# A change to a kernel

A Trainium2 kernel in raw Bass. Each change is traced through the code before it is run; then its result is given, and at the end why.

## The inputs

From the reference program:

~~~python
D_MODEL = 2048
BATCH = 1
SEQ = 256
DEPTH = 1
CHUNK = 64
EPS = 1e-6
MIX_WIDTH = D_MODEL
SSD_HEAD_DIM = 64
SSD_INNER = MIX_WIDTH // 2
SSD_HEADS = SSD_INNER // SSD_HEAD_DIM
SSD_GROUPS = 2
SSD_STATE = 128
SSD_CONV = 4
SSD_CONV_DIM = SSD_INNER + 2 * SSD_GROUPS * SSD_STATE
FOX_HEAD_DIM = 64
FOX_INNER = MIX_WIDTH - SSD_INNER
FOX_HEADS = FOX_INNER // FOX_HEAD_DIM
Q_BLOCK = 128
PEER_HEADS = 8
PEER_N_KEYS = 128
PEER_N_EXPERTS = PEER_N_KEYS * PEER_N_KEYS
PEER_KEY_DIM = 256
PEER_TOPK = 16
PEER_TOKEN_BLOCK = 128
IN_SPLITS = (SSD_INNER, SSD_CONV_DIM, SSD_HEADS, FOX_INNER, FOX_INNER, FOX_INNER, FOX_HEADS)
IN_PROJ_DIM = sum(IN_SPLITS)
N_MEM = 256
HEAD_DIM = 128
N_ATTN_HEADS = 8
ATTN_WIDTH = N_ATTN_HEADS * HEAD_DIM
CONV_CH = D_MODEL // 2
MIX_WIDTH_2 = ATTN_WIDTH + CONV_CH
IN_WIDTH = 3 * ATTN_WIDTH + 2 * CONV_CH
CONV_K = 31
MOBA_BLOCK = 256
MOBA_TOPK = 3
Q_CHUNK = 64
N_BUCKETS = 32
MAX_DISTANCE = 2048
N_CROSS_HEADS = 4
CROSS_HEAD_DIM = 128
def setup_inputs(seed=0):
    out = dict(first_inputs(seed))
    for name, value in second_inputs(seed + 1).items():
        if name != "x":
            out[name + "_2"] = value
    return out
def setup_inputs(seed=0):
    import zlib
    import numpy as np
    out = dict(_drawn_inputs(seed))
    spreads = {}
    factors = {'g_mix_2': 5.426,
     'conv_b_2': 3.152,
     'conv_ln_g_2': 5.822,
     'conv_ln_b_2': 6.466,
     'g_cross_2': 8.0,
     'g_mem_2': 8.0,
     'g_mlp_2': 9.465,
     'g_final_2': 7.911}
    for name, (base, spread) in spreads.items():
        noise = np.random.default_rng([zlib.crc32(name.encode()), seed]).standard_normal(out[name].shape)
        drawn = base * np.exp(spread * noise) if base else spread * noise
        out[name] = __import__('jax').numpy.asarray(drawn.astype(out[name].dtype))
    for name, factor in factors.items():
        out[name] = (out[name] * factor).astype(out[name].dtype)
    return out
~~~

## The kernel

This version passes the check below. Parts that the changes do not touch are left out, as marked.

~~~python
import numpy as np
import concourse.bass as bass
from concourse import mybir
from concourse.alu_op_type import AluOpType as ALU
from contextlib import ExitStack
F32 = mybir.dt.float32
F32R = mybir.dt.float32r
U32 = mybir.dt.uint32
ACT = mybir.ActivationFunctionType
AX = mybir.AxisListType
P = 128
D = 2048
T = 256
TT = T // P
KT = D // P
# ... lines 16 to 23 left out
PICKS = PEER_HEADS * TOPK
MIDDLE = TOPK + 7 * 8
PAIRS = MIDDLE + 8
SETS = [(0, 32), (32, 16)]
G = GJ = sum(n for _, n in SETS)
SET_DMAS = sum(P // n for _, n in SETS)
TD = T - G
# ... lines 31 to 45 left out
UNIT0, ROUND0 = {}, {}
_u = _g = 0
for _name, _kind, _n in STREAM:
    UNIT0[_name], ROUND0[_name] = _u, _g
# ... lines 50 to 69 left out
        self.eng, self.sem, self.n, self.loops = eng, sem, 0, []
# ... lines 71 to 92 left out
def build(nc, x_in, mem_in, stream, cols_in, consts_in, rows_in, wide_in, wdtf_in, keys_in,
          rel_in, onehot_in, u_rows, v_rows, out):
    ctx = ExitStack()
    with ctx:
        base = [-(-nc.sbuf_base // 32) * 32]
        def at(name, shape, dt, offset):
            return nc.alloc_sbuf_tensor_at(name, shape, dt, offset=offset)
# ... lines 100 to 106 left out
        def sem(name):
            return ctx.enter_context(nc.semaphore(name))
# ... lines 109 to 113 left out
        a1_both = sb("a1_both", [P, KT, 2, T], F32R)
        a1 = [a1_both[:, :, h, :] for h in range(2)]
# ... lines 116 to 120 left out
        work_at = base[0]
# ... lines 122 to 132 left out
        stat = sb("stat", [P, 16])
        pick_idx = sb("pick_idx", [G, PICKS], U32)
        pick_f = sb("pick_f", [G, PICKS])
        row_idx = sb("row_idx", [P, GJ], U32)
        row_gate = sb("row_gate", [P, GJ])
        row_dot = sb("row_dot", [P, GJ])
        row_rs = sb("row_rs", [P, len(SETS)])
# ... lines 140 to 147 left out
        def C(name, a=0, b=None):
            lo, hi = CONSTS[name]
            return consts[:, lo + a:(hi if b is None else lo + b)]
        def col(name, i):
            return cols[:, COLS[name][0] + i:COLS[name][0] + i + 1]
        inT = at("inT", [P, 20, T], F32, work_at)
        qk_pad = at("qk_pad", [P, 4, 4, T], F32, work_at + 20480)
        v1 = at("v1", [P, TT, 1024], F32, work_at + 36864)
        token = at("token", [P, T], F32, wdtf_at)
        rms = at("rms", [P, 2, T], F32, work_at + 45056)
        wd = [at("wd_hi", [P, KT, 32], F32R, work_at + 20480), at("wd_lo", [P, KT, 32], F32R, work_at + 22528)]
        dtf = at("dtf", [32, T], F32, work_at + 24576)
        junk_first = at("junk_first", [P, D], F32, work_at + 8192)
# ... lines 161 to 165 left out
        fox_p = at("fox_p", [P, 4, 384], F32, work_at + 8192)
        fox_t = at("fox_t", [P, 2, 384], F32, work_at + 14336)
        moba_t = at("moba_t", [P, ATTN_HEADS, 384], F32, work_at + 16384)
        moba_p = at("moba_p", [P, 3, 384], F32, work_at + 28672)
        cross_p = at("cross_p", [P, 2, 512], F32, work_at + 16384)
        cross_t = at("cross_t", [P, 2, 512], F32, work_at + 20480)
        act0 = at("act0", [P, KT, T], F32, work_at)
# ... lines 173 to 180 stand in the diff
        top_i = [at(f"top_i{tt}", [P, 16, TOPK], U32, o + 1024) for tt, o in enumerate((pk, wdtf_at))]
        top_x = at("top_x", [P, 16, TOPK], U32, pk + 2048)
        sc = at("sc", [P, TT, PEER_HEADS, TOPK], F32, pk + 3072)
        pos = [at(f"pos{tt}", [P, PEER_HEADS, TOPK], U32, pk + o) for tt, o in enumerate((4096, 12928))]
        posab = at("posab", [P, 2, PICKS], U32, pk + 4608)
# ... lines 186 to 188 left out
        picked = at("picked", [P, TT, 3, PICKS], F32, pk + 6656)
        pickT = at("pickT", [P, 3, T], F32, pk + 9728)
# ... lines 191 to 194 left out
        s_sb = [at("s_sb0", [P, 16, P], F32, a2_at + 24576), at("s_sb1", [P, 16, P], F32, work_at + 16384)]
        stage = at("stage", [P, 2, PEER_KEYS, TBLOCK], F32, a2_at + 16384)
        e0_both = at("e0_both", [P, 2, 8192], F32R, a2_at + 16384)
        act1 = at("act1", [P, KT, T], F32, a2_at)
# ... lines 199 to 207 left out
        conv = at("conv", [P, CONV_TILES, T], F32, work_at)
        k2 = at("k2", [P, ATTN_HEADS, T], F32, work_at + 8192)
        v2 = at("v2", [P, TT, 1024], F32, work_at + 8192)
        ln_buf = at("ln_buf", [P, 2, T], F32, wdtf_at)
        accT = at("accT", [P, KT, T], F32, x_at)
        got = at("got", [P, 2, D], F32, work_at)
        xw = at("xw", [P, D], F32, work_at)
        wide2 = at("wide2", [P, D], F32, work_at + 8192)
        rows_at = work_at + 16384 + 4 * TBLOCKS * 4 * TBLOCK * 4
# ... lines 217 to 226 left out
        bank = [psum(f"bank{i}") for i in range(8)]
# ... lines 228 to 232 left out
        bank_free = sem("bank_free")
# ... lines 234 to 296 left out
        s_keys = sem("s_keys")
        sk_done = sem("sk_done")
        sk_copied = sem("sk_copied")
        sm_dve = sem("sm_dve")
        sm_act = sem("sm_act")
# ... lines 302 to 307 stand in the diff
        g_write = [sem(f"g_write{i}") for i in range(2)]
        g_early = sem("g_early")
        g_full = [sem(f"g_full{i}") for i in range(4)]
        s_xd = sem("s_xd")
        idx_done = sem("idx_done")
        s_idx = sem("s_idx")
        s_rows = [sem(f"s_rows{i}") for i in range(len(SETS))]
# ... lines 315 to 354 left out
        xw_d = nc.dram_tensor("xw_scratch", (G, D), F32, kind="Internal").ap()
# ... lines 356 to 358 left out
        NQ = {n: i for i, n in enumerate(NORMS)}
        SQ = {n: i for i, n in enumerate(n for n in NORMS if n not in ("ln2", "final"))}
        OUT1_FREE, DOWN_FREE = 4 * ROUND0["out1"] + 4, 4 * ROUND0[f"down{FF_ROUNDS - 1}"] + 4
        BUILDS = ["ln1", "ln2"] + [f"u{r}" for r in range(2, PEER_ROUNDS)] + ["gmem", "gmix", "gcross", "gmlp"]
        BUILDS += [f"up{r}" for r in range(FF_ROUNDS)]
        BQ = {n: 16 * i for i, n in enumerate(BUILDS)}
        TRQ = {n: 16 * i for i, n in enumerate(n for n in BUILDS if n[0] != "u")}
        RING = {n: 2 if n == "gmem" else 4 for n in NORMS + ["gmix"]}
        BUILT = {n: a2 if n in ("gmix", "gcross") else a1 for n in NORMS + ["gmix"]}
        RU, RB, RT = 32, 24, 16
        EB = 32
        GROUPS = TD // 4
# ... lines 371 to 376 stand in the diff
            return e0_both[:, half, k * T:k * T + TD]
        def e1_tile(half, k):
            at0 = k * T if half else E1_HI + k * TD
            return e1_both[:, at0:at0 + TD]
        def e1_pair(k):
            hi = e1_tile(0, k)
            return bass.AP(tensor=hi.tensor, offset=hi.offset,
                           ap=[[E1_SPAN, P], [k * T - E1_HI - k * TD, 2], [1, TD]])
        NEAR0, NEAR1 = UNIT0["u1"], UNIT0["ck"]
# ... lines 386 to 388 left out
        def high(k, near):
            return split[k % NEAR if near else k % RAW]
        def low(k, near):
            return split[NEAR + k % NEAR][:, :] if near else raw_lo[:, k % RAW, :]
# ... lines 393 to 398 left out
        LAY_AT = [SETS[0][1] - 20 + 2 * c for c in range(P // SETS[1][1])]
# ... lines 400 to 408 left out
        def set_of(j):
            return next(i for i, (t0, n) in enumerate(SETS) if t0 <= j < t0 + n)
# ... lines 411 to 432 left out
        KEYS_AT = {2 * h + 3: h for h in range(PEER_HEADS)}
# ... lines 434 to 469 left out
        def _(pool):
# ... lines 471 to 477 left out
            own.do(eng.memset(stat[:, 12:14], -0.5))
            eng.memset(half_pow[:, :], -0.5).then_inc(pow_set, 1)
            def rsqrt(name):
                eng.wait_ge(sq_done, TT * (SQ[name] + 1))
                own.do(eng.tensor_scalar(stat[:, 4:6], stat[:, 0:2], 1.0 / D, EPS, ALU.mult, ALU.add))
                root = eng.tensor_tensor(stat[:, 2:4], stat[:, 4:6], stat[:, 12:14], ALU.pow)
                if name == "gcross":
                    own.do(root)
                    root = eng.tensor_scalar(stat[:, 14:16], stat[:, 2:4], -1.0, None, ALU.mult)
                if name == "gmlp":
                    own.do(root)
                    root = eng.tensor_tensor(stat[:, 14:16], stat[:, 2:4], stat[:, 2:4], ALU.mult)
# ... lines 490 to 505 left out
            eng.tensor_tensor(stat[:, 2:4], stat[:, 4:6], stat[:, 12:14], ALU.pow).then_inc(rs_done, 1)
            eng.wait_ge(mm_done, UNIT0["wq"])
            eng.dma_start(keys[:, :, :], keys_in).then_inc(s_keys, 16)
            eng.wait_ge(resid, 2)
            eng.dma_start(x_d.rearrange("(t p) d -> p t d", p=P), x[:, :, :]).then_inc(s_xd, 16)
            eng.wait_ge(s_xd, 16)
            eng.wait_ge(tr_done, TRQ["ln2"] + 16)
# ... lines 513 to 526 stand in the diff
            def gather(n):
                src = u_rows if n < GJ else v_rows
                eng.indirect_dma_start(got[:, n % 2, :], None, src,
                                       bass.IndirectOffsetOnAxis(ap=row_idx[:, n % GJ:n % GJ + 1], axis=0))\
                    .then_inc(s_got[n % 2], 16)
            for i in range(2):
# ... lines 533 to 538 stand in the diff
                    load_gates(r, g)
            eng.wait_ge(s_idx, 16 * 3 * SET_DMAS)
            eng.wait_ge(mm_done, UNIT0["e1"])
            gather(0)
            gather(1)
            eng.wait_ge(mm_done, UNIT0["u2"])
            def lay_group(i, c):
                t0, n = SETS[i]
                eng.dma_start(set_rows[i][c * n:c * n + n, :], xw_d[t0:t0 + n, :]).then_inc(s_rows[i], 16)
            for c in range(P // SETS[0][1]):
# ... lines 549 to 588 left out
        def _(act):
            eng = nc.scalar
            def hi(landed, k):
                eng.wait_ge(raw_full[k % RAW], landed)
                eng.activation(high(k, is_near(k))[:, :], raw[:, k % RAW, :], ACT.Copy).then_inc(hi_done, 1)
# ... lines 594 to 634 left out
            def square(name, src, tt):
                junk = junk_early if name in ("ln1", "ln2") else junk_cross if name == "gcross" else \
                    set_rows[0] if name == "gmem" else junk_late
                eng.activation(junk[:, :], src[:, tt, :], ACT.Square, accum_out=stat[:, tt:tt + 1]).then_inc(sq_done, 1)
# ... lines 639 to 661 left out
            def head_copy(a, i):
# ... lines 663 to 666 left out
                eng.activation(a["t"][:, i % a["t_slots"], 0:a["width"]], bank[6][:, 0:a["width"]], ACT.Copy).then_inc(at_tc, 1)
# ... lines 668 to 676 left out
            eng.activation(wd[0][:, :, :], wdtf[:, :, :], ACT.Copy).then_inc(wd_done, 1)
# ... lines 678 to 682 left out
            eng.activation(junk_early[:, :], x[:, 1, :], ACT.Square, accum_out=stat[:, 1:2]).then_inc(sq_done, 1)
            hi(16, 1)
            eng.wait_ge(s_sp, 1)
            eng.activation(dtf[:, :], bank[3][0:32, 0:T], ACT.Copy).then_inc(dtf_done, 1)
# ... lines 687 to 696 left out
            def mix_unit(s):
                u = UNIT0["v1"] + s
                eng.wait_ge(mm_done, u + 1)
                if s < 8:
                    if s % 4 == 3:
                        for tt in range(TT):
                            eng.activation(v1[:, tt, (s // 4) * 512:(s // 4) * 512 + 512], bank[2 * (s // 4) + tt][:, :],
                                           ACT.Copy, scale=stat[:, 2 + tt:3 + tt]).then_inc(bank_free, 1)
                ahead(u)
                if 8 <= s < 16:
                    eng.wait_ge(bank_free, 4 * ROUND0["z"] + 4 + s - 7)
# ... lines 708 to 748 left out
            def norm_chunk(c):
                cs = slice(c * 512, c * 512 + 512)
                eng.activation(norm[:, 1, cs], x[:, 1, cs], ACT.Copy, scale=stat[:, 3:4]).then_inc(norm_act, 1)
# ... lines 752 to 759 left out
            for s in range(WQ_STEPS):
                if s in KEYS_AT:
                    h = KEYS_AT[s]
                    eng.wait_ge(sk_done, h + 1)
                    for tt in range(TT):
                        eng.activation(s_sb[tt][:, 2 * h:2 * h + 2, :], bank[4 + h % 4][:, tt * T:tt * T + T]
                                       .rearrange("p (a n) -> p a n", a=2), ACT.Copy).then_inc(sk_copied, 1)
                if s < 16:
                    eng.wait_ge(mm_done, UNIT0["wq"] + s + 1)
                    eng.activation(qT[:, s, :], bank[s % 4][:, 0:T], ACT.Copy).then_inc(bank_free, 1)
                    ahead(UNIT0["wq"] + s)
            def gelu0(g, j):
                eng.activation(act0[:, g * 4 + j, 0:TD], bank[j][:, 0:TD], ACT.Gelu).then_inc(bank_free, 1)
# ... lines 773 to 778 left out
            feature("u0", 16, 0, gelu0, unroll=True, between=gate_exp)
            def evict_group(q):
# ... lines 781 to 783 left out
                eng.wait_ge(g_mm, 4 * q + 4)
                eng.activation(stage[:, half, :, 4 * (q % 4):4 * (q % 4) + 4].rearrange("p n t -> p t n"),
                               bank[4 + q % 4][:, :].rearrange("p (t n) -> p t n", t=4), ACT.Copy).then_inc(g_evict, 1)
                if q % 4 == 3:
                    eng.wait_ge(g_evict, q + 1)
                    eng.dma_start(gates_d[block, :, :], stage[:, half, :, :].rearrange("p n t -> p (n t)"))\
                        .then_inc(g_write[half], 16)
# ... lines 791 to 805 stand in the diff
            def row_gelu():
                for i, (t0, n) in enumerate(SETS):
                    ts = slice(t0, t0 + n)
                    eng.activation(row_dot[:, ts], row_dot[:, ts], ACT.Gelu, scale=row_rs[:, i:i + 1]).then_inc(row_act, 1)
            def cast(r, k):
                eng.wait_ge(g_used, 16 * r + k + 1)
                eng.activation(a2[0][:, k, G:T], tmp[:, k % 4, 0:TD], ACT.Copy).then_inc(act_hi, 1)
            for r in range(2, PEER_ROUNDS):
                for k in range(16):
# ... lines 815 to 818 left out
                    eng.activation(tmp[:, j, 0:TD], bank[j][:, TD:2 * TD], ACT.Copy).then_inc(pair_copied, 1)
                    eng.wait_ge(pair_sum, 16 * (r - 2) + k + 1)
                    eng.activation(tmp[:, j, 0:TD], tmp[:, j, 0:TD], ACT.Gelu).then_inc(tmp_full, 1)
# ... lines 822 to 858 left out
            for j in range(8):
# ... lines 860 to 863 left out
                if j < 4:
                    eng.activation(ckT[:, j, :], bank[(j + 2) % 4][:, 0:T], ACT.Copy).then_inc(bank_free, 1)
                if j == 3:
                    eng.wait_ge(bank_free, 4 * ROUND0["cv"] + 4)
                    eng.sem_inc(bank_free, 2)
                ahead(UNIT0["ck"] + j)
            for tt in range(TT):
                eng.activation(cv[:, tt, :], bank[2 + tt][:, :], ACT.Copy).then_inc(bank_free, 1)
            def mix2_unit(s):
# ... lines 873 to 875 left out
                if s < 16 and s % 2 == 0:
                    eng.activation(val[:, i, :], bank[s % 4][:, 0:T], ACT.Copy).then_inc(bank_free, 1)
# ... lines 878 to 881 left out
                elif s < 32 and s % 2 == 0:
                    eng.activation(q2[:, i, :], bank[s % 4][:, 0:T], ACT.Copy, scale=128 ** -0.5).then_inc(bank_free, 1)
                elif s < 32:
                    eng.activation(k2[:, i, :], bank[s % 4][:, 0:T], ACT.Copy).then_inc(bank_free, 1)
# ... lines 886 to 893 left out
            for s in range(MIX2_STEPS):
                if s == 5:
                    eng.wait_ge(s_relT, 1)
                    eng.activation(relT[:, 0:REL], bank[5][0:ATTN_HEADS, 0:REL], ACT.Copy).then_inc(relT_done, 1)
# ... lines 898 to 914 left out
                for n in (4, 5):
                    for i in range(4 * (n - 4), 4 * (n - 4) + 4) if s == LN_AT + n else ():
                        eng.wait_ge(cn_silu, i + 1)
                        eng.activation(a1[0][:, ATTN_HEADS + i, :], conv[:, i, :], ACT.Copy).then_inc(cn_hi, 1)
# ... lines 919 to 927 left out
            for s in range(CROSS_HEADS):
# ... lines 929 to 933 left out
                eng.activation(cqT[:, s, :], bank[s][:, 0:T], ACT.Copy, scale=128 ** -0.5).then_inc(bank_free, 1)
# ... lines 935 to 949 left out
            def half(r, n0):
                def evict(g, j):
                    eng.wait_ge(tmp_split, lin(n0 + j - 3, (r, RT), (g, 4)))
                    eng.activation(tmp[:, j, :], bank[j][:, T:2 * T], ACT.Copy).then_inc(tmp_full, 1)
# ... lines 954 to 966 left out
            eng.activation(x[:, 1, 1024:2048], x[:, 1, 1024:2048], ACT.Copy, scale=stat[:, 3:4]).then_inc(fin_act, 1)
        @block.vector
        def _(dve):
# ... lines 970 to 1035 left out
            def resid_ready():
                own.do(eng.memset(stat[:, 8:9], 0.0))
                eng.memset(stat[:, 9:10], 0.0).then_inc(resid, 2)
# ... lines 1039 to 1049 left out
            def head_max(a, i):
# ... lines 1051 to 1065 left out
                else:
                    if i == 0:
                        eng.wait_ge(rs_done, NQ["gcross"] + 1)
                    eng.tensor_tensor(amax[:, i % 4, :], amax[:, i % 4, :], stat[:, 14:16], ALU.mult).then_inc(at_max, 1)
# ... lines 1070 to 1143 left out
            eng.memset(stat[:, 10:11], 0.0).then_inc(sp_dve, 1)
# ... lines 1145 to 1147 left out
            def cumulative():
# ... lines 1149 to 1154 left out
                eng.memset(stat[:, 11:12], 0.0).then_inc(cum_dve, 1)
# ... lines 1156 to 1169 left out
            def masked_cb():
# ... lines 1171 to 1175 left out
                eng.memset(stat[:, 11:12], 0.0).then_inc(cbm_done, 1)
# ... lines 1177 to 1203 left out
            for s in range(MIX_STEPS):
                if s == 0:
                    cumulative()
                    eng.wait_ge(bank_free, 4 * ROUND0["v1"] + 4)
# ... lines 1208 to 1255 left out
            def sum_squares(done, out):
                eng.wait_ge(done, 4 * TT)
                own.do(eng.tensor_reduce(stat[:, 0:2], psq[:, 0, :, :], AX.X, ALU.add))
                eng.tensor_scalar(stat[:, 4:6], stat[:, 0:2], 1.0 / D, EPS, ALU.mult, ALU.add).then_inc(out, 1)
            sum_squares(lsq_done, lmean_done)
            def norm_chunk(c):
                cs = slice(c * 512, c * 512 + 512)
                eng.tensor_scalar(norm[:, 0, cs], x[:, 0, cs], stat[:, 2:3], None, ALU.mult).then_inc(norm_dve, 1)
# ... lines 1264 to 1301 left out
            for s in range(2 * PEER_HEADS + 6):
                for k in range(2):
                    one, two = KEYS_AT.get(s - 1 - k), KEYS_AT.get(s - 3 - k)
                    if one is None and two is None:
                        continue
                    if one is not None and k == 0:
                        eng.wait_ge(sk_copied, TT * (one + 1))
# ... lines 1309 to 1315 left out
                if s == 2:
                    eng.wait_ge(s_wide2, 16)
                    eng.tensor_tensor(xw[0:G, :], x[0:G, 0, :], wide2[0:G, :], ALU.mult).then_inc(xw_done, 1)
            own.do(eng.tensor_scalar(slot_x[:, :], C("iota", 0, TOPK), float(PEER_KEYS), None, ALU.mult))
            for tt in range(TT):
# ... lines 1321 to 1330 left out
                own.did(eng.tensor_scalar(upper[:, :], a, float(PEER_KEYS), 8.0 * PEER_KEYS, ALU.is_equal, ALU.mult))
# ... lines 1332 to 1338 left out
                eng.tensor_tensor(sc[:, tt, :, :], sc[:, tt, :, :],
                                  first[:, :].unsqueeze(2).to_broadcast([P, PEER_HEADS, TOPK]),
                                  ALU.subtract).then_inc(sm_dve, 1)
                for half in range(2):
                    if waiting:
                        fill()
                    own.do(eng.tensor_tensor(
                        differ[:, :, :].rearrange("p (h k) a -> p h k a", h=PEER_HEADS),
                        posab[:, half, :].rearrange("p (h k) -> p h k", h=PEER_HEADS).unsqueeze(3)
                        .to_broadcast([P, PEER_HEADS, TOPK, TOPK]),
                        tx[:, :, half, :].unsqueeze(2).to_broadcast([P, PEER_HEADS, TOPK, TOPK]), ALU.bitwise_xor))
                    if waiting:
                        fill()
                    own.do(eng.tensor_reduce(picked[:, tt, half, :], differ[:, :, :], AX.X, ALU.min))
            for tt in range(TT):
# ... lines 1354 to 1356 left out
                eng.tensor_tensor(picked[:, tt, 2, :].rearrange("p (h k) -> p h k", h=PEER_HEADS), sc[:, tt, :, :],
                                  gsum[:, tt, :].unsqueeze(2).to_broadcast([P, PEER_HEADS, TOPK]), ALU.mult)\
# ... lines 1359 to 1361 left out
            own.do(eng.scalar_tensor_tensor(pick_f[:, :], picked[0:G, 0, 0, :], float(PEER_KEYS), picked[0:G, 0, 1, :],
                                            ALU.mult, ALU.add))
            eng.tensor_copy(pick_idx[:, :], pick_f[:, :]).then_inc(idx_done, 1)
            eng.wait_ge(pickT_psum, 1)
            own.did(eng.tensor_copy(pickT[:, 0:2, :].rearrange("p a t -> p (a t)"), bank[6][:, :]))
# ... lines 1367 to 1386 stand in the diff
            def blocks(ap):
                return ap.rearrange("p (b t) -> p b t", t=TBLOCK)
            def weigh(tile, g, j):
                eng.tensor_tensor(blocks(tile), blocks(tile), gates_of(g, j), ALU.mult).then_inc(g_used, 1)
            def gated0(g):
                if g >= 2:
                    eng.wait_ge(g_full[g], 16)
                for j in range(4):
                    weigh(act0[:, 4 * g + j, 0:TD], g, j)
                if g % 2 == 0:
                    eng.wait_ge(g_write[g // 2], 16 * ((TBLOCKS + 1 - g // 2) // 2))
                for n in range(4 * g, 4 * g + 4):
                    eng.wait_ge(g_used, n + 1)
                    own.did(eng.tensor_copy(e0_tile(0, n), act0[:, n, 0:TD]))
                own.wait()
                for n in range(4 * g, 4 * g + 4):
                    eng.tensor_tensor(e0_tile(1, n), act0[:, n, 0:TD], e0_tile(0, n).bitcast(F32), ALU.subtract)\
                        .then_inc(a2_ready, 1)
            def gated1(k):
                if k == 0:
                    eng.wait_ge(s_idx, 16 * 3 * SET_DMAS)
                if k % 4 == 0:
                    eng.wait_ge(g_full[k // 4], 16 * (1 + (k >= 8)))
                weigh(act1[:, k, 0:TD], k // 4, k % 4)
                eng.wait_ge(g_used, 16 + k + 1)
                own.do(eng.tensor_copy(e1_tile(0, k), act1[:, k, 0:TD]))
                eng.tensor_tensor(e1_tile(1, k), act1[:, k, 0:TD], e1_tile(0, k).bitcast(F32), ALU.subtract)\
                    .then_inc(e1_ready, 1)
            def accumulate(r, k):
                eng.wait_ge(mm_done, UNIT0[f"e{r}"] + k + 1)
                acc = accT[:, k, G:T]
                if r == 0:
                    if k == 0:
                        eng.wait_ge(s_xd, 16)
                    own.do(eng.tensor_copy(acc, bank[k % 4][:, 0:TD]))
                else:
                    own.do(eng.tensor_tensor(acc, bank[k % 4][:, 0:TD], acc, ALU.add))
                eng.tensor_tensor(acc, bank[k % 4][:, TD:2 * TD], acc, ALU.add).then_inc(bank_free, 1)
            def pair_add(r, k):
                n, j = 16 * (r - 2) + k + 1, k % 4
                eng.wait_ge(pair_copied, n)
                eng.tensor_tensor(tmp[:, j, 0:TD], tmp[:, j, 0:TD], bank[j][:, 0:TD], ALU.add).then_inc(pair_sum, 1)
# ... lines 1429 to 1440 left out
            def job(n):
                rows_got = got[:, n % 2, :]
                if n == GJ:
                    eng.wait_ge(row_act, len(SETS))
# ... lines 1445 to 1450 left out
                rows_set, g = set_rows[set_of(m)], row_gate[:, m:m + 1]
                if n < GJ:
                    inst = eng.tensor_tensor_reduce(rows_got, rows_got, rows_set[:, :], 1.0, 0.0, ALU.mult, ALU.add, row_dot[:, n:n + 1])
                elif m in [t0 for t0, _ in SETS]:
# ... lines 1455 to 1459 left out
            def sel_add(i):
                t0, n = SETS[i]
                b = bank[(4, 6)[i]][:, 0:KT * n]
                eng.wait_ge(sel_done, i + 1)
                eng.tensor_copy(accT[:, :, t0:t0 + n], b.rearrange("p (k g) -> p k g", g=n)).then_inc(sel_added, 1)
# ... lines 1465 to 1479 left out
                own.do(eng.tensor_scalar(mean4[:, :], mean4[:, :], 1.0 / D, None, ALU.mult))
                own.do(eng.tensor_scalar(mean4[:, 0:2], mean4[:, 0:2], EPS, None, ALU.add))
                eng.scalar_tensor_tensor(mean4[:, 2:4], mean4[:, 0:2], EPS, mean4[:, 2:4], ALU.mult, ALU.add).then_inc(mean_done, 1)
            u1 = UNIT0["u1"]
            eng.wait_ge(g_early, TBLOCKS)
# ... lines 1485 to 1494 stand in the diff
                gated1(k)
            for k in range(16):
                accumulate(1, k)
                ahead(UNIT0["e1"] + k)
            for r in range(2, PEER_ROUNDS):
# ... lines 1500 to 1562 left out
            for s in range(MIX2_STEPS):
                if s >= 2 and s % 2 == 0 and s // 2 - 1 < CONV_TILES:
                    i = s // 2 - 1
                    eng.wait_ge(bank_free, 4 * ROUND0["vg"] + 4 + 2 * i + 2)
# ... lines 1567 to 1591 left out
                for n in (4, 5):
                    for i in range(4 * (n - 4), 4 * (n - 4) + 4) if s == LN_AT + n else ():
                        eng.wait_ge(cn_hi, i + 1)
                        eng.tensor_tensor(a1[1][:, ATTN_HEADS + i, :], conv[:, i, :],
                                          a1[0][:, ATTN_HEADS + i, :].bitcast(F32), ALU.subtract).then_inc(a2_ready, 1)
# ... lines 1597 to 1669 left out
            def scaled_half(tt, half):
                hs = slice(half * 1024, half * 1024 + 1024)
                eng.tensor_scalar(x[:, tt, hs], x[:, tt, hs], stat[:, 2 + tt:3 + tt], None, ALU.mult).then_inc(fin, 1)
# ... lines 1673 to 1686 left out
        def _(pe):
# ... lines 1688 to 1702 left out
            def feature_unit(j, done, act_t, built=None, between=None, c0=0, c1=T, tile=None, ready=None, b=None, near=False,
                             high_first=None):
                hi, lo = high(j, near), low(j, near)
                tile = tile or (lambda half, k: act_t[half][:, k, c0:c1])
                o = bank[j % 4 if b is None else b][:, 0:c1 - c0]
                if high_first is None:
                    high_first = not built and not ready
                call = calls(high_first, KT, between)
                def low_part(kt):
                    last = mm(o, lo[:, kt * P:kt * P + P], tile(0, kt), start=False, stop=kt == KT - 1)
                    if kt == KT - 1:
                        last.then_inc(mm_done, 1)
                    call(True, kt)
                eng.wait_ge(hi_done, done)
                if not high_first:
                    eng.wait_ge(split_done, done)
                for kt in range(KT):
                    if built and kt % 4 == 0:
                        eng.wait_ge(tmp_split, BQ[built] + kt + 4)
                    if ready:
                        ready(kt)
                    ks = slice(kt * P, kt * P + P)
                    mm(o, hi[:, ks], tile(0, kt), start=kt == 0, stop=False)
                    last = mm(o, hi[:, ks], tile(1, kt), start=False, stop=False)
                    if near and kt == KT - 1:
                        last.then_inc(mm_part, 1)
                    call(False, kt)
                    if not high_first:
                        low_part(kt)
                if high_first:
                    eng.wait_ge(split_done, done)
                    for kt in range(KT):
                        low_part(kt)
# ... lines 1736 to 1765 left out
            def part_unit(*args, **kw):
                paired_unit(*args, **kw, near=True)
# ... lines 1768 to 1773 left out
            def row_unit(j, done, banks, act_t, k0, first, end, ready=None, between=None, high_first=True):
                hi, lo = high(j, False), low(j, False)
                call = calls(high_first, 4, between)
                def low_part(k, tt):
                    ts, ns = slice(tt * P, tt * P + P), slice(k * 512, k * 512 + 512)
# ... lines 1779 to 1786 left out
                for k in range(4):
# ... lines 1788 to 1790 left out
                    for tt in range(TT):
                        o = banks[tt][:, :]
                        ts = slice(tt * P, tt * P + P)
# ... lines 1794 to 1885 left out
            for k in range(12):
                eng.wait_ge(bank_free, 4 * ROUND0["xbc"] + k + 1)
# ... lines 1888 to 1890 left out
            def cumulative():
# ... lines 1892 to 1896 left out
                mm(bank[7][0:FOX_HEADS, 64 + P:64 + T], sp[:, 1, 1, 16:32], C("ntri"), start=True, stop=True).then_inc(s_cum, 1)
# ... lines 1898 to 1934 left out
            def mean_square(i):
# ... lines 1936 to 1940 left out
                mm(bank[5][:, 0:T], C("ones"), tmp[:, i % 4, :], start=i % 4 == 0, stop=i % 4 == 3).then_inc(ms_done, 1)
# ... lines 1942 to 1947 left out
            def mix_side(s):
# ... lines 1949 to 1967 left out
                if 0 <= i < FOX_HEADS:
                    eng.wait_ge(bank_free, 4 * ROUND0["qk1"] + 4 + 2 * (i // 2) + 2)
# ... lines 1970 to 1974 left out
            def out1_unit(j):
                c, k = OUT1_ORDER[j]
                if k == 0:
                    eng.wait_ge(bank_free, 4 * ROUND0["out1"] + 2 * c + 2)
# ... lines 1979 to 1982 left out
            def mix_unit(s):
                if s < 8:
                    c = s // 4
                    if s % 4 == 0:
                        eng.wait_ge(bank_free, 4 * ROUND0["v1"] + 2 * c + 2)
                    row_unit(s, UNIT0["v1"] + s + 1, bank[2 * c:2 * c + 2], a1, 4 * (s % 4), s % 4 == 0, s % 4 == 3)
                elif s < 32:
                    eng.wait_ge(bank_free, 4 * ROUND0["z"] + (s - 8) + 1)
# ... lines 1991 to 2009 left out
            for s in range(WQ_STEPS):
                if s in KEYS_AT:
# ... lines 2012 to 2016 left out
                    eng.wait_ge(bank_free, 4 * ROUND0["wq"] + 4 + 2 * h + 2)
# ... lines 2018 to 2023 left out
                if s < 16:
                    eng.wait_ge(bank_free, 4 * ROUND0["wq"] + s + 1)
                    feature_unit(s, UNIT0["wq"] + s + 1, a1, "ln2" if s == 0 else None, rest_turn if s == 0 else None)
            feature("u0", 16, a1, c0=G)
            def picks_turn():
                eng.wait_ge(picks_done, TT)
                for n in range(3):
                    for tt in range(TT):
                        o = bank[6 + n // 2][:, (n % 2) * T + tt * P:(n % 2) * T + tt * P + P]
                        last = eng.transpose(o, picked[:, tt, n, :], C("ident"))
                last.then_inc(pickT_psum, 1)
            def gate_group(q):
                eng.wait_ge(ohb_done, q + 1)
# ... lines 2037 to 2044 stand in the diff
                groups = GATES_UNIT.get(k, [])
                places = GATES_AFTER if k else GATES_AFTER[-len(groups):]
                def between(kt, groups=groups, places=places):
                    if kt in places and places.index(kt) < len(groups):
                        gate_group(groups[places.index(kt)])
# ... lines 2050 to 2056 stand in the diff
                def ready(kt):
                    eng.wait_ge(tmp_split, lin(BQ[name] + kt + 1, (r, RT)))
                return ready
            with eng.Fori(0, PEER_ROUNDS - 3) as r:
                feature("u2", 16, a1_both, r, unit=part_unit, rb=EB, c0=G)
                feature("e2", 16, a2_both, r, unit=part_unit, rb=EB, c0=G, ready=gated_tile("u2", r))
            def sel_rows(i, h):
                t0, n = SETS[i]
                if h == 0:
                    eng.wait_ge(got_used, GJ + t0 + n)
                for kt in range(8 * h, 8 * h + 8):
                    last = mm(bank[(4, 6)[i]][:, kt * n:kt * n + n], set_rows[i][:, kt * P:kt * P + P], C("sel", t0, t0 + n),
# ... lines 2069 to 2071 left out
            for k in range(16):
                if k in (3, 4):
                    sel_rows(0, k - 3)
                eng.wait_ge(bank_free, 4 * ROUND0["u7"] + k + 1)
                part_unit(k, UNIT0["u7"] + k + 1, a1_both, c0=G)
            def acc_turn(c):
                if c > 0:
                    eng.wait_ge(acc_merged, 2 * c)
                eng.wait_ge(bank_free, 4 * ROUND0["e7"] + 4 + 4 * (c + 1))
                for tt in range(TT):
                    for i in range(4):
                        last = eng.transpose(bank[6 + tt][:, i * P:i * P + P], accT[:, 4 * c + i, tt * P:tt * P + P], C("ident"))
                    last.then_inc(acc_turned, 1)
            for j in range(16):
# ... lines 2086 to 2094 left out
                eng.wait_ge(bank_free, 4 * ROUND0["e7"] + j + 1)
# ... lines 2096 to 2099 left out
            for j in range(8):
# ... lines 2101 to 2105 left out
                eng.wait_ge(bank_free, 4 * ROUND0["ck"] + min(j + 3, 4) if j < 4 else 4 * ROUND0["cv"] + 2)
# ... lines 2107 to 2116 left out
            def mix2_side(s):
# ... lines 2118 to 2120 left out
                for i in range(CONV_TILES):
                    if s == CONV_END[i] + 1:
# ... lines 2123 to 2125 left out
                        mm(bank[5][:, 0:T], C("ones"), conv[:, i, :], start=i == 0, stop=i == CONV_TILES - 1).then_inc(mu_done, 1)
                if s == LN_AT + 2:
                    eng.wait_ge(cen_done, 1)
                    for i in range(CONV_TILES):
                        eng.wait_ge(csq_done, i + 1)
                        mm(bank[5][:, 0:T], C("ones"), val[:, i, :], start=i == 0, stop=i == CONV_TILES - 1).then_inc(var_done, 1)
            def mix2_inside(s, place):
                i, h = (s - HEAD2_AT) // 2, OUT2_AT.get(s)
                if place == 0 and (s - HEAD2_AT) % 2 == 0 and 0 <= i < ATTN_HEADS:
                    if i == 0:
                        eng.wait_ge(s_brev, 16)
                    eng.wait_ge(bank_free, 4 * ROUND0["qk2"] + 4 + 2 * i + 2)
# ... lines 2138 to 2140 left out
                if place == 1 and h is not None:
                    if h % 4 == 0:
                        eng.wait_ge(bank_free, 4 * ROUND0["v2"] + 4 + 2 * (h // 4) + 2)
                        eng.wait_ge(at_max, HEAD0["moba"] + ATTN_HEADS)
                    head_out(MOBA, h, lambda i, kb: v2[:, kb, i * P:i * P + P])
            def mix2_unit(s):
                done = UNIT0["vg"] + s + 1
                if s < 32:
                    eng.wait_ge(bank_free, 4 * ROUND0["vg"] + s + 1)
                    feature_unit(s, done, a2, "gmix" if s == 0 else None,
                                 lambda kt: mix2_inside(s, {3: 0, 10: 1}[kt]) if kt in (3, 10) else None)
                elif s < 40:
                    c = (s - 32) // 4
                    if s % 4 == 0:
                        eng.wait_ge(bank_free, 4 * ROUND0["v2"] + 2 * c + 2)
                    row_unit(s, done, bank[2 * c:2 * c + 2], a2, 4 * (s % 4), s % 4 == 0, s % 4 == 3,
                             between=lambda k: mix2_inside(s, k))
                else:
                    c, k = OUT2_ORDER[s - 40]
                    if k == 0:
                        eng.wait_ge(bank_free, 4 * ROUND0["out2"] + 2 * c + 2)
# ... lines 2162 to 2166 left out
                    row_unit(s, done, bank[2 * c:2 * c + 2], a1, 4 * k, k == 0, k == 1, ready=ready,
                             between=lambda n: mix2_inside(s, n))
# ... lines 2169 to 2184 left out
            def last_turn(name, freed):
                def between(kt):
# ... lines 2187 to 2192 left out
            def cross_score(i):
                eng.wait_ge(bank_free, 4 * ROUND0["cq"] + 4 + i + 1)
# ... lines 2195 to 2201 left out
            for s in range(CROSS_HEADS):
# ... lines 2203 to 2206 left out
                eng.wait_ge(bank_free, 4 * ROUND0["cq"] + s + 1)
# ... lines 2208 to 2239 left out
            for j in range(8, 16):
                c = (j // 4) % 2
                if j % 4 == 0:
                    eng.wait_ge(bank_free, 4 * ROUND0[down] + 4 + 2 * c + 2)
# ... lines 2244 to 2247 left out
            for tt in range(TT):
                ts = slice(tt * P, tt * P + P)
# ... lines 2250 to 2279 left out
        np.eye(P, dtype=np.float32), tri, np.ones((P, P), np.float32), -tri, 1 - tri,
        (p + c == P - 1).astype(np.float32), np.zeros((P, P), np.float32), causal,
        np.broadcast_to(np.arange(P, dtype=np.float32), (P, P)),
# ... lines 2283 to 2333 left out
~~~

## The check

Each version is built for the chip and then run in the instruction-level simulator with its race detector on. The run must end, and the outputs must be finite and agree with the reference within bounds. A version can fail by a data race, a semaphore race, a deadlock, NaN or inf, wrong values, a read of memory that it has not written, or a refusal by the build. The simulator fills memory that was never written with NaN and refuses most reads of bytes that still belong to an earlier tile.

## Change 1, to the kernel above

~~~diff
--- before.py
+++ after.py
@@ -173,8 +173,8 @@
         wide = at("wide", [P, D], F32, work_at)
         cand = at("cand", [P, 2, TT, PAIRS], F32, work_at + 24576)
         differ = at("differ", [P, PICKS, TOPK], U32, work_at + 24576)
-        pick_a = at("pick_a", [P, 8, P], F32, work_at + 24576)
-        pick_b = at("pick_b", [P, 8, P], F32, work_at + 28672)
+        pick_a = at("pick_a", [P, 12, P], F32, work_at + 23040)
+        pick_b = at("pick_b", [P, 12, P], F32, work_at + 29184)
         gbuf = at("gbuf", [P, 4, TBLOCKS, 4 * TBLOCK], F32, work_at + 16384)
         pk = work_at + 32768
         top_v = [at(f"top_v{tt}", [P, 16, TOPK], F32, o) for tt, o in enumerate((pk, wdtf_at))]
@@ -302,6 +302,10 @@
         picks_done = sem("picks_done")
         pickT_psum = sem("pickT_psum")
         oha_done = sem("oha_done")
+        places_done = sem("places_done")
+        oha_scaled = sem("oha_scaled")
+        act1_half = sem("act1_half")
+        act1_sum = sem("act1_sum")
         ohb_done = sem("ohb_done")
         g_mm = sem("g_mm")
         g_evict = sem("g_evict")
@@ -371,6 +375,9 @@
         GATES_AFTER = (2, 5, 8, 11, 15)
         GATES_UNIT = {(q + 2) // 5: [n for n in range(GROUPS) if (n + 2) // 5 == (q + 2) // 5] for q in range(GROUPS)}
         LAST_GROUP = max(GATES_UNIT)
+        SCALED_BY_POOL = [q for q in range(1, GROUPS) if (q + 2) % 5 in (0, 2, 4)]
+        POOL_NTH = {q: n for n, q in enumerate(SCALED_BY_POOL)}
+        DVE_NTH = {q: n for n, q in enumerate(q for q in range(GROUPS) if q not in POOL_NTH)}
         def e0_pair(k):
             return e0_both[:, :, k * T:k * T + TD]
         def e0_tile(half, k):
@@ -513,14 +520,11 @@
             eng.dma_start(wide2[0:G, :], wide_in[2:3, :].partition_broadcast(G)).then_inc(s_wide2, 16)
             eng.wait_ge(xw_done, 1)
             eng.dma_start(xw_d, xw[0:G, :]).then_inc(s_xw, 16)
-            eng.wait_ge(idx_done, 1)
-            for i, (t0, n) in enumerate(SETS):
-                ts = slice(t0, t0 + n)
-                for c in range(P // n):
-                    ps, js = slice(c * n, c * n + n), slice(c * n, c * n + n)
-                    eng.dma_start(row_idx[ps, ts], pick_idx[ts, js]).then_inc(s_idx, 16)
-                    eng.dma_start(row_gate[ps, ts], picked[ts, 0, 2, js]).then_inc(s_idx, 16)
-                    eng.dma_start(row_rs[ps, i:i + 1], stat[ts, 2:3]).then_inc(s_idx, 16)
+            for n, q in enumerate(SCALED_BY_POOL):
+                eng.wait_ge(places_done, n + 1)
+                for i in range(4):
+                    one, t = pick_a[:, 4 * (q % 3) + i, :], G + 4 * q + i
+                    eng.tensor_scalar(one, one, pickT[:, 2, t:t + 1], None, ALU.mult).then_inc(oha_scaled, 1)
             def load_gates(r, g):
                 src = gates_d[:, :, (16 * r + 4 * g) * TBLOCK:(16 * r + 4 * g + 4) * TBLOCK]
                 eng.dma_start(gbuf[:, g, :, :], src.rearrange("b p n -> p b n")).then_inc(g_full[g], 16)
@@ -533,6 +537,14 @@
                 eng.wait_ge(g_write[i], 16 * ((TBLOCKS + 1 - i) // 2))
             load_gates(0, 2)
             load_gates(0, 3)
+            eng.wait_ge(idx_done, 1)
+            for i, (t0, n) in enumerate(SETS):
+                ts = slice(t0, t0 + n)
+                for c in range(P // n):
+                    ps, js = slice(c * n, c * n + n), slice(c * n, c * n + n)
+                    eng.dma_start(row_idx[ps, ts], pick_idx[ts, js]).then_inc(s_idx, 16)
+                    eng.dma_start(row_gate[ps, ts], picked[ts, 0, 2, js]).then_inc(s_idx, 16)
+                    eng.dma_start(row_rs[ps, i:i + 1], stat[ts, 2:3]).then_inc(s_idx, 16)
             for r in range(1, 3):
                 for g in range(4):
                     eng.wait_ge(g_used, 16 * (r - 1) + 4 * (g + 1))
@@ -791,15 +803,22 @@
                     eng.activation(gbuf[:, 0:2, block:block + 1, :].rearrange("p g b n -> p (g b) n"),
                                    stage[:, half, 0:8, :].rearrange("p (g n) t -> p g (n t)", g=2), ACT.Copy)\
                         .then_inc(g_early, 1)
+            def gelu1(k):
+                eng.wait_ge(act1_sum, k + 1)
+                eng.activation(act1[:, k, 0:TD], act1[:, k, 0:TD], ACT.Gelu).then_inc(bank_free, 1)
             for k in range(16):
                 u, groups = UNIT0["u1"] + k, GATES_UNIT.get(k, [])
                 for q in groups[:4]:
                     evict_group(q)
                 eng.wait_ge(mm_done, u + 1)
-                eng.activation(act1[:, k, 0:TD], bank[k % 4][:, 0:TD], ACT.Gelu).then_inc(bank_free, 1)
+                eng.activation(act1[:, k, 0:TD], bank[k % 4][:, TD:2 * TD], ACT.Copy).then_inc(act1_half, 1)
                 ahead_near(u)
+                if k >= 2:
+                    gelu1(k - 2)
                 for q in groups[4:]:
                     evict_group(q)
+            gelu1(14)
+            gelu1(15)
             for name in ("e0", "e1"):
                 for k in range(16):
                     ahead_near(UNIT0[name] + k)
@@ -1367,20 +1386,30 @@
             own.did(eng.tensor_copy(pickT[:, 2, :], bank[7][:, 0:T]))
             own.wait()
             def picks(q):
-                if q >= 2:
-                    eng.wait_ge(g_mm, 4 * (q - 1))
-                j = 4 * (q % 2)
-                eng.tensor_tensor(pick_b[:, j:j + 4, :], C("iota").unsqueeze(1).to_broadcast([P, 4, P]),
-                                  pickT[:, 1, G + 4 * q:G + 4 * q + 4].unsqueeze(2).to_broadcast([P, 4, P]),
+                if q >= 3:
+                    eng.wait_ge(g_mm, 4 * (q - 2))
+                j = 4 * (q % 3)
+                iota4 = C("iota").unsqueeze(1).to_broadcast([P, 4, P])
+                ts = slice(G + 4 * q, G + 4 * q + 4)
+                eng.tensor_tensor(pick_b[:, j:j + 4, :], iota4, pickT[:, 1, ts].unsqueeze(2).to_broadcast([P, 4, P]),
                                   ALU.is_equal).then_inc(ohb_done, 1)
+                if q in POOL_NTH:
+                    eng.tensor_tensor(pick_a[:, j:j + 4, :], iota4, pickT[:, 0, ts].unsqueeze(2).to_broadcast([P, 4, P]),
+                                      ALU.is_equal).then_inc(places_done, 1)
+                    return
                 for i in range(4):
                     t = G + 4 * q + i
                     eng.tensor_scalar(pick_a[:, j + i, :], C("iota"), pickT[:, 0, t:t + 1], pickT[:, 2, t:t + 1],
                                       ALU.is_equal, ALU.mult).then_inc(oha_done, 1)
+            def add_half1(k):
+                eng.wait_ge(act1_half, k + 1)
+                eng.tensor_tensor(act1[:, k, 0:TD], act1[:, k, 0:TD], bank[k % 4][:, 0:TD], ALU.add).then_inc(act1_sum, 1)
             for k in range(LAST_GROUP + 1):
                 for n, q in enumerate(GATES_UNIT[k]):
                     if n == min(2, len(GATES_UNIT[k]) - 1):
                         ahead(UNIT0["u1"] + k - 1)
+                        if k >= 2:
+                            add_half1(k - 2)
                     picks(q)
             def gates_of(slot, j):
                 return gbuf[:, bass.ds(slot, 1), :, j * TBLOCK:(j + 1) * TBLOCK].rearrange("p a b t -> p (a b) t")
@@ -1485,10 +1514,13 @@
             gated0(0)
             for k in range(LAST_GROUP, 16):
                 ahead(u1 + k)
+                add_half1(k - 1)
                 if k == LAST_GROUP:
                     gated0(1)
                 if k in (LAST_GROUP + 1, LAST_GROUP + 2):
                     gated0(k - LAST_GROUP + 1)
+            add_half1(15)
+            eng.wait_ge(bank_free, 4 * ROUND0["e0"] + 4)
             for k in range(16):
                 accumulate(0, k)
                 ahead(UNIT0["e0"] + k)
@@ -2037,8 +2069,11 @@
                 if q >= 4:
                     eng.wait_ge(g_evict, q - 3)
                 for i in range(4):
-                    eng.wait_ge(oha_done, 4 * q + i + 1)
-                    j = 4 * (q % 2) + i
+                    if q in POOL_NTH:
+                        eng.wait_ge(oha_scaled, 4 * POOL_NTH[q] + i + 1)
+                    else:
+                        eng.wait_ge(oha_done, 4 * DVE_NTH[q] + i + 1)
+                    j = 4 * (q % 3) + i
                     mm(bank[4 + q % 4][:, i * P:i * P + P], pick_b[:, j, :], pick_a[:, j, :], start=True, stop=True)\
                         .then_inc(g_mm, 1)
             for k in range(16):
@@ -2050,7 +2085,7 @@
                 eng.wait_ge(bank_free, 4 * ROUND0["u1"] + k + 1)
                 if k == 0:
                     picks_turn()
-                feature_unit(k, UNIT0["u1"] + k + 1, a1, between=between, c0=G, near=True)
+                part_unit(k, UNIT0["u1"] + k + 1, a1_both, between=between, c0=G)
             feature("e0", 16, None, unit=part_unit, tile=e0_pair, c1=TD, ready=lambda kt: eng.wait_ge(a2_ready, Z_TILES + kt + 1))
             feature("e1", 16, None, unit=part_unit, tile=e1_pair, c1=TD, ready=lambda kt: eng.wait_ge(e1_ready, kt + 1))
             def gated_tile(name, r):
~~~

### Trace

1. The diff, hunk by hunk.
 - `pick_a`, `pick_b`: 8 to 12 rows, moved to work_at+23040 and work_at+29184.
 - Four new semaphores: `places_done`, `oha_scaled`, `act1_half`, `act1_sum`.
 - `SCALED_BY_POOL`, `POOL_NTH`, `DVE_NTH` number the groups.
 - Pool: the `idx_done` wait and the `s_idx` DMAs move behind `load_gates(0, 3)`. A loop scaling `pick_a` takes their place.
 - ACT: u1 copies bank columns TD:2*TD into `act1` and applies Gelu two units later.
 - DVE: `picks` rotates three slots, and `add_half1` adds bank columns 0:TD.
 - DVE tail: `add_half1(k - 1)`, `add_half1(15)` and a `bank_free` wait before `accumulate`.
 - PE: waits split by group kind, slot `q % 3`, and u1 uses `part_unit` on `a1_both`.

2. Constants. G=48, TD=208, GROUPS=52. Four groups of 4 tokens fill a block, so TBLOCK=16 and TBLOCKS=13. `GATES_UNIT`: unit 0 has q=0..2, unit 1 has 3..7, unit 10 has 48..51. LAST_GROUP=10.

3. Placement. `pick_a` is 12*128*4=6144 bytes: 23040 to 29184. `pick_b` is 29184 to 35328. One gbuf slot is 13*64*4=3328 bytes, so slots 0 and 1 end at 16384+6656=23040. Does the early ACT copy into `gbuf[:, 0:2, ...]` touch `pick_a`? It ends exactly where `pick_a` begins. Slots 2 and 3 (23040 to 29696) do overlap, but `load_gates(0, 2)` follows both full `g_write` waits. Those need every eviction, and each eviction needs `g_mm` 4q+4, so all reads of the picks are over.

4. `pick_b` also runs past pk=32768 by 2560 bytes, over `top_v0` (pk), `top_i0` (pk+1024) and part of `top_x` (pk+2048). The printed last use is `tx` in the bitwise_xor step on DVE, before `picked` is complete. `sc` starts at pk+3072, `picked` at pk+6656, and `pickT` at pk+9728. All printed live ones lie beyond 2560. `s_sb1` ends at 24576 and was consumed by scoring before this. `differ` is DVE's own, finished before the transposes and `own.wait()`. Closed for the printed tensors; the placements in lines 186 to 188 and 191 to 194 are left out.

5. Rotation. `picks(3)` reuses slot 0 after `g_mm` 4, meaning all four matmuls of q=0. `picks(51)` waits 196, meaning groups 0..48 are done, and 48 shares slot 0 with 51. PE reads `4 * (q % 3) + i`, the same slot. The Pool scaling of a slot precedes its matmuls, so the `g_mm` wait also covers Pool's access.

6. Counts. Pool's q are 2, 3, 5, 7, 8, 10 and so on. For q=2, DVE increments `places_done` to 1, Pool waits 1 and makes `oha_scaled` 1..4, and PE waits `4*0+i+1`. For q=3, Pool waits 2 and PE waits 5..8. DVE groups are 0, 1, 4, ...; q=4 has DVE_NTH 2, so PE waits `oha_done` 9..12, matching eight earlier increments. Each semaphore has one incrementing engine. The Trainium skill says GpSimd is strict FIFO per Q7 core and that completion needs all eight cores, so completion follows order.

7. Is the Pool operand legal and written? `tensor_scalar` is in place in SBUF with pointer `pickT[:, 2, t:t + 1]`. Token t=G+4q+i reaches 255. `pickT` is written by DVE from banks 6 and 7, and `own.wait()` precedes `picks`, so `places_done` publishes it. Consecutive Pool instructions here touch separate rows, so the cross-core warning of the Trainium skill's GPSIMD page is not met. A place of 1.0 times the gate gives the old value.

8. Removed and moved block. Who needs `s_idx`? `gather(0)` waits it after the DMAs are issued. `gated1(0)` waits it on DVE. Before that wait DVE needs `g_full[2]` and `g_full[3]`, whose loads now precede the idx DMAs and depend only on `g_write`. Can picked or stat change meanwhile? `stat[:, 2:4]` is next written by Pool's later rsqrt, behind its `s_idx` wait; gbuf ends at 29696, below `picked`. DVE's e1 writing stays behind `s_idx`. The delay opens no printed overwrite.

9. `part_unit` for u1: two halves of 208 columns, 416 fp32, fit one bank. u2 already calls it with `a1_both` and c0=G, giving hi·hi at 0:TD and hi·lo plus low at TD:2*TD, as `pair_add` and the u2 copy use. Whether `paired_unit` takes `between` lies in lines 1736 to 1765, left out.

10. Bank access. ACT waits `mm_done` u+1 and reads bank k%4, DVE waits `act1_half` k+1 and reads the same bank, and ACT waits `act1_sum` k+1 before Gelu and the `bank_free` increment. PE unit k+4 writes only after that increment. No two engines are in the bank together, and the in-place writes on `act1[:, k]` are chained.

11. Trips of `add_half1`. In the group loop k=2..10 gives 0..8, each once, since `n == min(2, len - 1)` occurs once per unit. The tail k=10..15 gives 9..14, then 15. ACT: `gelu1(0..13)`, then 14 and 15. All sixteen match.

12. Deadlock? PE unit 4 needs `gelu1(0)`, in ACT trip 2 after unit 2. DVE reaches `add_half1(0)` in trip 2 after `picks(8)` and `picks(9)`, needing at most group 7, of unit 1. Middle: PE group 17+1 waits `g_evict` 15, evicted in ACT trip 3 (q=13..16 first). Group 21 waits 18, so q=17, behind `gelu1(1)`; but unit 3 is complete by then, so DVE has passed `add_half1(1)`. Tail: DVE waits `g_early` 13, needing ACT trip 10's evictions, whose predecessor `gelu1(7)` uses `add_half1(7)` from DVE trip 9. Unit 13 needs `gelu1(9)`, whose add follows only `ahead(u1 + 10)`. ACT's `ahead_near` precedes its gelu in each trip, so that trip's weight splitting does not wait for it.

13. Semaphore mixing on `bank_free`. u1 frees come from ACT and accumulate frees from DVE. The new wait at `4 * ROUND0["e0"] + 4` holds DVE until all sixteen Gelus are in, base 4R+4. PE's waits for e0 at 4R+1..4R+4 can be met only by ACT, and 4R+5 onward by DVE. The same wait orders `weigh(act1...)` in `gated1` after the Gelus.

14. Weighing. No printed access is left unordered and no count disagrees. The riskiest new access is `pick_b` reaching 2560 bytes into the top-k area; DVE's own completed reads and `own.wait()` close it for the printed tensors. The next is the shared `bank_free`, closed by `eng.wait_ge(bank_free, 4 * ROUND0["e0"] + 4)`. The remaining doubt is in left-out lines (`paired_unit`, small tensors, `ahead`). The forecast is that the version passes.

Verdict before the run: it passes the check (chance of passing: 82 in 100).

### Result

The version passed the check. It also gave the right result on a Trainium2 chip.

## Why change 1 passed

A near version failed with a semaphore race:

~~~text
SemaphoreRace: DVE (I-6097) increments semaphore 108:bank_free from 100 to 101 and is not ordered after PE (I-15206)'s wait for it >= 98, which can be met by Activation (I-1962) (incremented it to 98) and also by this update: on hardware the wait may pass after either.
~~~

From that version to this one:

~~~diff
--- before.py
+++ after.py
@@ -1521,4 +1521,5 @@
                     gated0(k - LAST_GROUP + 1)
             add_half1(15)
+            eng.wait_ge(bank_free, 4 * ROUND0["e0"] + 4)
             for k in range(16):
                 accumulate(0, k)
~~~

The easiest place to break was `bank_free`, now raised by ACT's late Gelus and then by DVE's `accumulate`. In trip 15 ACT raises `act1_half` to 16 before `gelu1(13)`, and `gelu1(14)` and `gelu1(15)` come later still. DVE passes `add_half1(15)` on `act1_half` alone, so three ACT frees may be outstanding.

e0 unit 0 on PE needs only `4 * ROUND0["e0"] + 1`, which `gelu1(12)` supplies. Its `mm_done` lets `accumulate(0, 0)` raise `bank_free`. In the near version nothing ordered that increment against the remaining Gelus.

The message fits a base of 96 (likely, as `ROUND0` is not printed): PE waits for 98 for e0 unit 1, ACT's increment to 98 is `gelu1(13)`, and DVE's 100 to 101 is the first accumulate. The rule behind the message: an increment that a wait did not count, and that could also meet it, must be ordered after that wait or after the increments that the wait counted.

The added `eng.wait_ge(bank_free, 4 * ROUND0["e0"] + 4)` holds DVE until all sixteen Gelus are counted. ACT alone then meets 97 to 100, and DVE alone goes on from 101. It does not hang: those Gelus wait on `act1_sum`, which DVE has already raised, and the run ended. The near version on a chip: not run.

The trace in hindsight. The forecast was right. Step 13 decided it: it split `bank_free` into ACT's share up to 4R+4 and DVE's from 4R+5, as the near message confirms.

Step 7 is false in "Token t=G+4q+i reaches 255": Pool's last group is q=50, so its last token is 251; only DVE's q=51 reaches 255. Step 12 is false in "whose add follows only `ahead(u1 + 10)`": `eng.wait_ge(g_early, TBLOCKS)` and `gated0(0)` also precede `add_half1(9)`. Neither changes the outcome.

Steps 4 and 9 rested in part on left-out lines, the small tensors and `paired_unit`. The simulator pass settles those doubts for the simulator, and the chip's right result was reported separately.

To carry over. When a change delays one engine's increments of a semaphore that another engine raises next, check that, for each wait that counts those increments, the second engine's first increment is ordered after the wait or after the increments that it counted, not merely after the first engine's last read of the shared bank.
